# Two-layer trunk with FFN, RWKV, causal attention and cross-attention

A Trainium2 kernel in Tile, and a series of changes to it. Each change is traced through the code, then its result is given.

The kernel runs two layers on 512 tokens of width 1024, with feed-forward blocks around a mixer and a cross-attention. Projections through `three` split each operand into two float32r parts and sum three matmuls in PSUM. In the mixer, four head pairs pass through `rwkv_scaled`, `rwkv_inverse` and `rwkv_states`, which handle eight chunks of 64 tokens; work for pair `hp + 1` is traced before `rwkv_states` of pair `hp`, so the two can overlap. `TagPool` gives every tag one slot unless its dictionary names more. Tile orders the engines by tracked reads and writes and lets a slot pass on once every access to its earlier tile is done.

## The inputs

The reference program's inputs, by name, type and shape:

~~~text
x: float32 [1, 512, 1024]
mem: float32 [1, 256, 1024]
positions: int32 [1, 512]
ffn1_norm: float32 [2, 1024]
ffn1_w_in: float32 [2, 1024, 5632]
ffn1_w_out: float32 [2, 2816, 1024]
mix_norm: float32 [2, 1024]
mix_w_in: float32 [2, 1024, 3364]
mix_w_out: float32 [2, 1024, 1024]
fox_f_bias: float32 [2, 4]
fox_q_gain: float32 [2, 64]
fox_k_gain: float32 [2, 64]
moba_q_gain: float32 [2, 64]
moba_k_gain: float32 [2, 64]
rwkv_mu: float32 [2, 1824]
rwkv_w0: float32 [2, 512]
rwkv_w2: float32 [2, 64, 512]
rwkv_a0: float32 [2, 512]
rwkv_a2: float32 [2, 64, 512]
rwkv_g2: float32 [2, 160, 512]
rwkv_k_k: float32 [2, 512]
rwkv_k_a: float32 [2, 512]
rwkv_r_k: float32 [2, 8, 64]
rwkv_ln_w: float32 [2, 512]
rwkv_ln_b: float32 [2, 512]
xattn_norm: float32 [2, 1024]
xattn_mem_norm: float32 [2, 1024]
xattn_w_q: float32 [2, 1024, 512]
xattn_w_kv: float32 [2, 1024, 1024]
xattn_q_gain: float32 [2, 128]
xattn_k_gain: float32 [2, 128]
xattn_w_out: float32 [2, 512, 1024]
ffn2_norm: float32 [2, 1024]
ffn2_w_in: float32 [2, 1024, 5632]
ffn2_w_out: float32 [2, 2816, 1024]
~~~

## The kernel

This version passes the check below. Parts that the changes do not touch are left out, as marked.

~~~python
import numpy as np
import concourse.bass as bass
from concourse import mybir
from concourse.masks import make_identity
F32 = mybir.dt.float32
F32R = mybir.dt.float32r
BF16 = mybir.dt.bfloat16
I32 = mybir.dt.int32
AF = mybir.ActivationFunctionType
ALU = mybir.AluOpType
AX = mybir.AxisListType
PSUM = bass.MemoryType.PSUM
P = 128
D = 1024
KC = D // P
S = 512
NT = S // P
DEPTH = 2
FF = 2816
EPS = 1e-6
Z_R = 772 + 768
Z_LO = Z_R + 3 * 512
DECAY = float(np.exp(-0.5))
GN_EPS = 64e-5
INV_FREQ = [1.0, 0.1939227432012558, 0.03760603070259094, 0.007292664609849453, 0.0014142135623842478,
            0.00027424818836152554, 5.3182957344688475e-05, 1.0313385246263351e-05]
TWO_PI = 2 * np.pi
MAGIC = 1.5 * 2.0 ** 23
SAFE_PI = float(np.nextafter(np.float32(np.pi), np.float32(0)))
def _pi_parts():
    a = float(np.round(TWO_PI * 2 ** 6) / 2 ** 6)
    b = float(np.round((TWO_PI - a) * 2 ** 18) / 2 ** 18)
    return a, b, float(np.float32(TWO_PI - a - b))
PI_PARTS = _pi_parts()
_INS = ['x', 'mem', 'positions', 'ffn1_norm', 'ffn1_w_in', 'ffn1_w_out', 'mix_norm', 'mix_w_in', 'mix_w_out',
# ... lines 36 to 39 left out
H = (slice(0, 64), slice(64, 128))
def c3(ap):
    return ap.rearrange("p (c t) -> p c t", c=8)
def f32(ap):
    return ap.bitcast(F32)
class TagPool:
    def __init__(self, pool, bufs):
        self.pool, self.bufs = pool, bufs
    def tile(self, shape, dtype, name, tag):
        return self.pool.tile(shape, dtype, name=name, tag=tag, bufs=self.bufs.get(tag, 1))
class Trunk:
    def __init__(self, tc, ins, out):
        self.tc, self.nc, self.ins, self.out = tc, tc.nc, ins, out
    def load_raw(self, src, kc, cols, dst=None, off=0):
        if dst is None:
            dst = self.wpool.tile([P, KC * 256], F32, name="wraw", tag="wraw")
        v = dst[:, :kc * cols].rearrange("p (k n) -> p k n", k=kc)
        self.nc.sync.dma_start(v, src.rearrange("(k p) n -> p k n", p=P))
        return v
    def split(self, v, gain=None):
        nc = self.nc
        a, n = v.shape[1], v.shape[2]
        hi = self.wpool.tile([P, 1024], F32R, name="whi", tag="whi")
        lo = self.wpool.tile([P, 1024], F32R, name="wlo", tag="wlo")
        hv = hi[:, :a * n].rearrange("p (a n) -> p a n", a=a)
        lv = lo[:, :a * n].rearrange("p (a n) -> p a n", a=a)
        nc.scalar.activation(hv, v, AF.Copy)
        nc.vector.tensor_sub(lv, v, f32(hv))
        return hv, lv
    def three(self, ps, lh, ll, rh, rl, start, stop):
        mm = self.nc.tensor.matmul
        mm(ps, lh, rh, start=start, stop=False)
        mm(ps, lh, rl, start=False, stop=False)
        mm(ps, ll, rh, start=False, stop=stop)
    def setup(self, const):
        nc, ins = self.nc, self.ins
        self.ident = const.tile([P, P], F32, name="ident")
        make_identity(nc, self.ident)
        self.ones = const.tile([P, P], F32, name="ones")
# ... lines 79 to 89 left out
        self.params = const.tile([P, DEPTH, n], F32, name="params")
    def load_params(self, pool, pspool):
        nc, ins = self.nc, self.ins
        n = self.nparam
        for l in range(DEPTH):
            st = pool.tile([P, P], F32, name="pstage", tag="pstage")
# ... lines 96 to 106 left out
            ps = pspool.tile([P, 512], F32, name="psx", tag="st")
            nc.tensor.transpose(ps[:, :n], st[:n, :], self.ident[:n, :n])
            nc.vector.tensor_copy(self.params[:, l, :], ps[:, :n])
    def par(self, name, l, i=0):
        o = self.poff[name] + i
        return self.params[:, l, o:o + 1]
    def load_x(self, pool, pspool):
        nc = self.nc
        xin = self.ins['x'][0]
        toks = []
        for t in range(NT):
            xt = pool.tile([P, D], F32, name="xtok", tag="xtok")
            nc.sync.dma_start(xt, xin[t * P:(t + 1) * P, :])
            toks.append(xt)
        return toks
    def x_in_chunk(self, toks, pspool, m):
        nc = self.nc
        ps = pspool.tile([P, 512], F32, name="psx", tag="st")
        for t in range(NT):
            nc.tensor.transpose(ps[:, t * P:(t + 1) * P], toks[t][:, m * P:(m + 1) * P], self.ident)
        nc.vector.tensor_copy(self.x[:, m, :], ps)
    def norm_begin(self, name, l, pool):
        self.nrm = (name, l, pool)
        self.xh = self.xg.tile([P, KC, S], F32R, name="xh", tag="xh")
        self.xl = self.xg.tile([P, KC, S], F32R, name="xl", tag="xl")
        self.sqacc = pool.tile([P, S], F32, name="sqacc", tag="sqacc")
    def norm_chunk(self, m, pspool):
# ... lines 134 to 142 left out
        sq = pool.tile([P, S], F32, name="sq", tag="sq")
# ... lines 144 to 147 left out
        ps = pspool.tile([P, 512], F32, name="psx", tag="st")
# ... lines 149 to 152 left out
        ms = self.small.tile([P, NT], F32, name="ms", tag="ms")
        nc.vector.tensor_scalar(ms, ps[:, :NT], 1.0 / D, EPS, op0=ALU.mult, op1=ALU.add)
        self.rs = self.small.tile([P, NT], F32, name="rs", tag="rs")
        self.rsqrt(self.rs, ms)
        psb = pspool.tile([P, 512], F32, name="psx", tag="st")
        for t in range(NT):
            nc.tensor.transpose(psb[:, t * P:(t + 1) * P], self.rs[:, t:t + 1].to_broadcast([P, P]), self.ident)
        self.rsb = self.small.tile([P, S], F32, name="rsb", tag="rsb")
        nc.scalar.activation(self.rsb, psb, AF.Copy)
    def rsqrt(self, out, in_):
        self.nc.gpsimd.tensor_tensor(out, in_, self.mhalf.to_broadcast(list(in_.shape)), op=ALU.pow)
    def project_out(self, pspool, chunks, w, coef, after=None):
        nc = self.nc
        kc = w.shape[0] // P
        for u in range(4):
            raw = self.load_raw(w[:, u * 256:(u + 1) * 256], kc, 256)
            for j in range(2):
                m = 2 * u + j
                wh, wl = self.split(raw[:, :, j * P:(j + 1) * P])
                ps = pspool.tile([P, 512], F32, name="acc", tag="acc")
# ... lines 173 to 178 left out
    def ffn(self, ap, sp, hpool, l, which, nxt):
# ... lines 180 to 183 left out
        for first, nu in ((0, 4), (4, 4), (8, 3)):
            chunks = []
            for u in range(first, first + nu):
                raws = [self.load_raw(w_in[:, o + u * 256:o + (u + 1) * 256], KC, 256) for o in (0, FF)]
                for j in range(2):
                    pss = []
                    for raw in raws:
                        wh, wl = self.split(raw[:, :, j * P:(j + 1) * P])
                        ps = ap.tile([P, 512], F32, name="acc", tag="acc")
# ... lines 193 to 195 left out
                    g = hpool.tile([P, S], F32, name="g", tag="g")
                    nc.vector.tensor_tensor(g, pss[0], rsb, op=ALU.mult)
                    nc.scalar.activation(g, g, AF.Silu)
                    up = hpool.tile([P, S], F32, name="up", tag="up")
                    nc.vector.tensor_tensor(up, pss[1], rsb, op=ALU.mult)
                    nc.gpsimd.tensor_tensor(up, up, g, op=ALU.mult)
                    th = hpool.tile([P, S], F32R, name="th", tag="th")
                    tl = hpool.tile([P, S], F32R, name="tl", tag="tl")
# ... lines 204 to 208 left out
                    def after(m):
                        self.store_chunk(sp, hpool, m)
                else:
                    self.norm_begin(*nxt, hpool)
                    def after(m):
                        self.norm_chunk(m, sp)
            self.project_out(ap, chunks, w_out[first * 256:(first + nu) * 256, :], 0.5, after)
    def store_chunk(self, pspool, pool, m):
        nc = self.nc
        ps = pspool.tile([P, 512], F32, name="psx", tag="st")
        for t in range(NT):
            nc.tensor.transpose(ps[:, t * P:(t + 1) * P], self.x[:, m, t * P:(t + 1) * P], self.ident)
        o = pool.tile([P, S], F32, name="o", tag="g")
        nc.vector.tensor_copy(o, ps)
        nc.sync.dma_start(self.out[0].rearrange("(t p) d -> p t d", p=P)[:, :, m * P:(m + 1) * P],
                          o.rearrange("p (t d) -> p t d", t=NT))
    def make_masks(self, const, tmp):
        nc = self.nc
        self.mhalf = const.tile([P, 1], F32, name="mhalf")
        nc.vector.memset(self.mhalf, -0.5)
        self.blk = const.tile([P, P], F32, name="blk")
# ... lines 230 to 232 left out
        self.upper = const.tile([P, P], F32, name="upper")
        nc.gpsimd.affine_select(out=self.upper, in_=self.ones, pattern=[[1, P]], compare_op=ALU.is_ge, fill=0.0,
                                base=0, channel_multiplier=-1)
        self.gmask = const.tile([P, 2, 64], F32, name="gmask")
# ... lines 237 to 241 left out
        self.lmask = const.tile([P, 64], F32, name="lmask")
        t1 = tmp.tile([P, 64], F32, name="lmask1", tag="lmask1", bufs=1)
# ... lines 244 to 251 left out
        self.id64 = const.tile([P, 64], F32, name="id64")
        nc.vector.tensor_copy(self.id64[0:64, :], self.ident[0:64, 0:64])
        nc.vector.tensor_copy(self.id64[64:128, :], self.ident[64:128, 64:128])
        self.id16 = const.tile([P, 16, 16], F32, name="id16")
# ... lines 256 to 258 left out
        self.cmask = const.tile([P, S], BF16, name="cmask")
        nc.vector.memset(self.cmask, 1.0)
        nc.vector.memset(c3(self.cmask)[:, :, 0:1], 0.0)
        self.identb = const.tile([P, P], BF16, name="identb")
        nc.vector.tensor_copy(self.identb, self.ident)
        self.maskb = const.tile([P, P], BF16, name="maskb")
        zb = tmp.tile([P, P], BF16, name="zb", tag="zb", bufs=1)
# ... lines 266 to 268 left out
    def make_scratch(self, tmp):
        z = tmp.tile([P, S], F32, name="zs", tag="zs", bufs=1)
        self.nc.gpsimd.memset(z, 0.0)
        self.scA = [self.tc.dram_tile([2, 8, 64, 64], F32, name=f"scA{i}") for i in range(2)]
        self.scP = [self.tc.dram_tile([2, 8, 64, 64], F32, name=f"scP{i}") for i in range(2)]
        for sc in self.scP:
            self.nc.gpsimd.dma_start(sc.rearrange("h c s t -> (h c s t)").rearrange("(p n) -> p n", p=P), z)
    def derive_params(self, const):
        nc = self.nc
        d = self.dpar = const.tile([P, DEPTH, 13], F32, name="dpar")
        for l in range(DEPTH):
            for o, name in ((0, 'rwkv_w0'), (4, 'rwkv_a0')):
                nc.vector.tensor_scalar(d[:, l, o:o + 4], self.params[:, l, self.poff[name]:self.poff[name] + 4], 0.5, None,
                                        op0=ALU.mult)
            o = self.poff['rwkv_k_a']
            nc.vector.tensor_scalar(d[:, l, 8:12], self.params[:, l, o:o + 4], -1.0, 1.0, op0=ALU.mult, op1=ALU.add)
            nc.vector.tensor_copy(d[:, l, 12:13], self.par('fox_q_gain', l))
            nc.vector.tensor_scalar(d[0:64, l, 12:13], self.par('fox_q_gain', l)[0:64], 0.125, None, op0=ALU.mult)
    def rope_tables(self, const, pool, pspool):
        nc = self.nc
        pi = pool.tile([NT, P], I32, name="posi", tag="posi")
        nc.scalar.dma_start(pi, self.ins['positions'][0].rearrange("(t p) -> t p", p=P))
        pf = pool.tile([NT, P], F32, name="posf", tag="posf")
        nc.vector.tensor_copy(pf, pi)
        ps = pspool.tile([P, 512], F32, name="psx", tag="st")
        nc.tensor.transpose(ps[:, :NT], pf, self.ident[:NT, :NT])
        pos = pool.tile([P, NT], F32, name="pos", tag="pos")
        nc.vector.tensor_copy(pos, ps[:, :NT])
        ang = pool.tile([P, NT, 8], F32, name="ang", tag="ang")
        for i, f in enumerate(INV_FREQ):
            nc.vector.tensor_scalar(ang[:, :, i], pos, f, None, op0=ALU.mult)
        k = pool.tile([P, NT, 8], F32, name="kk", tag="kr")
        r = pool.tile([P, 2, NT, 8], F32, name="rr", tag="rr")
# ... lines 302 to 311 left out
        self.sc = const.tile([P, 2, NT, 8], F32, name="sc")
        nc.scalar.activation(self.sc, r, AF.Sin)
    def zproj(self, pspool, wh, wl, m):
        ps = pspool.tile([P, 512], F32, name="acc", tag="acc")
        for k in range(KC):
            self.three(ps[:m], wh[:, k, :], wl[:, k, :], self.xh[:, k, :], self.xl[:, k, :], k == 0, k == KC - 1)
        return ps
    def shift(self, ps, m, mu, out):
        nc = self.nc
        z = self.rw.tile([P, S + 1], F32, name="zt", tag="zt")
        nc.gpsimd.memset(z[:m, 0:1], 0.0)
        nc.vector.tensor_tensor(z[:m, 1:], ps[:m], self.rsb[:m], op=ALU.mult)
        nc.gpsimd.tensor_tensor(out, z[:m, 0:S], z[:m, 1:], op=ALU.subtract)
        nc.vector.scalar_tensor_tensor(out, out, mu, z[:m, 1:], op0=ALU.mult, op1=ALU.add)
    def rwkv_prep(self, l, ap):
        nc, rw = self.nc, self.rw
        w = self.ins['mix_w_in'][l]
        raw = self.load_raw(w[:, Z_LO:Z_LO + 256], KC, 256)
        rawb = self.wpool.tile([P, KC * 256], F32, name="wraw", tag="wraw")[:, :KC * 36].rearrange("p (k n) -> p k n", k=KC)
        nc.sync.dma_start(rawb[:, :, 0:32], w[:, Z_LO + 256:Z_LO + 288].rearrange("(k p) n -> p k n", p=P))
        nc.sync.dma_start(rawb[:, :, 32:36], w[:, 768:772].rearrange("(k p) n -> p k n", p=P))
        self.tw = rw.tile([P, S], F32, name="tw", tag="tw")
        ps = self.zproj(ap, *self.split(raw[:, :, 0:P]), P)
        self.shift(ps, P, self.par('rwkv_mu', l, 12), self.tw)
        nc.scalar.activation(self.tw[0:64], self.tw[0:64], AF.Tanh)
        self.gs = []
        for i, m in ((0, P), (1, 32)):
            g = rw.tile([P, S], F32, name=f"gs{i}", tag=f"gs{i}")
            if i == 0:
                ps = self.zproj(ap, *self.split(raw[:, :, P:2 * P]), P)
            else:
                ps = self.zproj(ap, *self.split(rawb), 36)
                self.fox_gates(l, ps, ap)
            self.shift(ps, m, self.par('rwkv_mu', l, 13 + i)[:m], g[:m])
            nc.scalar.activation(g[:m], g[:m], AF.Tanh, scale=0.5)
            nc.vector.tensor_scalar(g[:m], g[:m], 0.5, 0.5, op0=ALU.mult, op1=ALU.add)
            self.gs.append(g)
    def fox_gates(self, l, ps, ap):
        nc, rw = self.nc, self.rw
        fb = rw.tile([P, 1], F32, name="fb", tag="fb")
        with nc.allow_non_contiguous_dma(reason="four biases"):
            nc.scalar.dma_start(fb[32:36, :], self.ins['fox_f_bias'][l].unsqueeze(1))
        fz = rw.tile([P, S], F32, name="fz", tag="e")
        nc.vector.tensor_tensor(fz[32:36], ps[32:36], self.rsb[32:36], op=ALU.mult)
        nc.vector.tensor_scalar(fz[32:36], fz[32:36], fb[32:36], None, op0=ALU.add)
        pf = ap.tile([P, 512], F32, name="acc", tag="acc")
        for t in range(NT):
            nc.tensor.transpose(pf[:, t * 4:t * 4 + 4], fz[32:36, t * P:(t + 1) * P], self.ident[32:36, 32:36])
        f = rw.tile([P, 16], F32, name="f", tag="f")
        nc.vector.tensor_copy(f, pf[:, :16])
        e = rw.tile([P, 16], F32, name="fe", tag="fe")
        nc.vector.scalar_tensor_tensor(e, f, -1.0, f, op0=ALU.mult, op1=ALU.min)
        nc.scalar.activation(e, e, AF.Exp)
        q = rw.tile([P, 16], F32, name="fq", tag="fq")
# ... lines 366 to 368 left out
        t2 = rw.tile([P, 16], F32, name="ft", tag="ft")
# ... lines 370 to 376 left out
        pc = ap.tile([P, 512], F32, name="acc", tag="acc")
# ... lines 378 to 383 left out
        nc.vector.tensor_copy(qk[:, :, 0:4, 64], c)
        nc.gpsimd.memset(qk[:, :, 0:4, 65:66], 1.0)
        nc.gpsimd.memset(qk[:, :, 4:8, 64:65], 1.0)
        nc.vector.tensor_scalar(qk[:, :, 4:8, 65], c, -1.0, None, op0=ALU.mult)
    def rwkv_z(self, l, hp, ap):
        w, rw = self.ins['mix_w_in'][l], self.rw
        krv = []
        for i, nm in ((1, "k"), (0, "r"), (2, "v")):
            raw = self.load_raw(w[:, Z_R + i * 512 + hp * P:Z_R + i * 512 + hp * P + P], KC, P)
            pz = self.zproj(ap, *self.split(raw), P)
            out = rw.tile([P, S], F32, name="z" + nm, tag="z" + nm)
            self.shift(pz, P, self.par('rwkv_mu', l, 4 * i + hp), out)
            krv.append(out)
        return krv
    def rwkv_scaled(self, l, hp, krv, rp):
        nc, rw = self.nc, self.rw
        mm, tr = nc.tensor.matmul, nc.tensor.transpose
        ch = slice(hp * P, hp * P + P)
        k, r, v = krv
        st = {"v": v}
        def ps():
            return rp.tile([P, 512], F32, name="el", tag="el")
        def e():
            return rw.tile([P, S], F32, name="e", tag="e")
        lw = rw.tile([P, P], F32, name="lw", tag="lw")
        nc.scalar.dma_start(lw[0:64, :], self.ins['rwkv_w2'][l][:, ch])
        nc.scalar.dma_start(lw[64:128, :], self.ins['rwkv_a2'][l][:, ch])
        kkg = self.par('rwkv_k_k', l, hp)
        sq = e()
        nc.scalar.activation(sq, k, AF.Square, scale=kkg)
        pn = ps()
        for t in range(NT):
            mm(pn[:, 2 * t:2 * t + 2], sq[:, t * P:(t + 1) * P], self.blk[:, 63:65], start=True, stop=True)
        rn = rw.tile([P, 8], F32, name="rn", tag="rn")
        nc.vector.tensor_scalar(rn, pn[:, :8], 1e-24, None, op0=ALU.max)
        self.rsqrt(rn, rn)
        pw = ps()
        mm(pw, lw[0:64, :], self.tw[0:64, :], start=True, stop=True)
        ld = e()
        nc.scalar.activation(ld, pw, AF.Tanh, scale=0.5, bias=self.dpar[:, l, hp:hp + 1])
        nc.vector.tensor_scalar(ld, ld, -0.5 * DECAY, -0.5 * DECAY, op0=ALU.mult, op1=ALU.add)
        L = e()
        nc.vector.tensor_tensor_scan(L, self.cmask, ld, 0.0, op0=ALU.mult, op1=ALU.add)
        Dt = rw.tile([P, 8, 65], F32, name="Dt", tag="Dt")
        nc.gpsimd.memset(Dt[:, :, 0:1], 1.0)
        nc.scalar.activation(Dt[:, :, 1:65], c3(L), AF.Exp)
        Di = rw.tile([P, S], F32, name="Di", tag="Di")
        nc.scalar.activation(Di, L, AF.Exp, scale=-1.0)
        DC = st["DC"] = rw.tile([P, 8, 1], F32, name="DC", tag="DC")
        nc.vector.tensor_copy(DC, Dt[:, :, 64:65])
        pa = ps()
        mm(pa, lw[64:128, :], self.tw[64:128, :], start=True, stop=True)
        a = rw.tile([P, S], F32, name="a", tag="a")
        nc.scalar.activation(a, pa, AF.Tanh, scale=0.5, bias=self.dpar[:, l, 4 + hp:5 + hp])
        nc.vector.tensor_scalar(a, a, 0.5, 0.5, op0=ALU.mult, op1=ALU.add)
        rx = e().rearrange("p (g d) -> p g d", g=8)
        nc.vector.tensor_copy(rx, rn.unsqueeze(2).to_broadcast([P, 8, 64]))
        pb = ps()
        for t in range(NT):
# ... lines 443 to 445 left out
        u = e()
        nc.vector.tensor_scalar(u, a, self.par('rwkv_k_a', l, hp), self.dpar[:, l, 8 + hp:9 + hp], op0=ALU.mult, op1=ALU.add)
        nc.gpsimd.tensor_tensor(k, k, u, op=ALU.mult)
        nc.vector.tensor_tensor(a, a, kk, op=ALU.mult)
        b = a
        E = st["E"] = rw.tile([P, 8, 2, 64], F32, name="E", tag="E")
        B = st["B"] = rw.tile([P, 8, 2, 64], F32, name="B", tag="B")
# ... lines 453 to 456 left out
        for h in range(2):
            nc.scalar.activation(E[H[h], :, 1 - h, :], c3(v[H[h]]), AF.Copy)
        R = st["R"] = rw.tile([P, 8, 64], F32, name="R", tag="R")
        nc.vector.tensor_tensor(R, c3(r), Dt[:, :, 1:65], op=ALU.mult)
        nc.vector.scalar_tensor_tensor(r, r, self.par('rwkv_r_k', l, hp), k, op0=ALU.mult, op1=ALU.mult)
        pbn = ps()
        mm(pbn, self.blk, r, start=True, stop=True)
        nc.vector.tensor_tensor(v, v, pbn, op=ALU.mult)
        return st
    def rwkv_inverse(self, l, hp, st, rp):
        nc, rw = self.nc, self.rw
        mm, tr = nc.tensor.matmul, nc.tensor.transpose
        E, B, R, DC = st["E"], st["B"], st["R"], st["DC"]
        def ps(c=8):
            return rp.tile([P, 512], F32, name="t1", tag="t1").rearrange("p (c t) -> p c t", c=c)
        G = st["G"] = rw.tile([P, 2, 8, 64], F32, name="G", tag="G")
        for h in range(2):
            pg = ps()
            for c in range(8):
                mm(pg[:, c, :], B[H[h], c].rearrange("p a b -> p (a b)"), E[H[h], c, h, :], start=True, stop=True)
            nc.vector.tensor_tensor(G[:, h], pg, self.gmask[:, 0:1, :].to_broadcast([P, 8, 64]), op=ALU.mult)
        scA, scP = self.scA[hp % 2], self.scP[hp % 2]
        for h in range(2):
            nc.sync.dma_start(scA[h].rearrange("c s t -> s c t"), G[H[h], h])
        A = rw.tile([64, 16, 16], F32, name="A16", tag="A16")
        for q in range(4):
            d = slice(16 * q, 16 * q + 16)
            nc.sync.dma_start(A[d], scA.rearrange("h c s t -> (h c) s t")[:, d, d])
        I = rw.tile([64, 16, 16], F32, name="P16", tag="P16")
        tmp = rw.tile([64, 16, 16], F32, name="T16", tag="T16")
        nc.vector.tensor_copy(I, self.id16[0:64])
        for u in range(15, 0, -1):
            n = 16 - u
            nc.vector.tensor_tensor(tmp[:, 0:u, 0:n], A[:, 0:u, u:u + 1].to_broadcast([64, u, n]),
                                    I[:, u:u + 1, u:16].to_broadcast([64, u, n]), op=ALU.mult)
            nc.vector.tensor_tensor(I[:, 0:u, u:16], I[:, 0:u, u:16], tmp[:, 0:u, 0:n], op=ALU.subtract)
        for q in range(4):
            d = slice(16 * q, 16 * q + 16)
            nc.sync.dma_start(scP.rearrange("h c s t -> (h c) s t")[:, d, d], I[d])
        Pf = st["Pf"] = rw.tile([P, 8, 64], F32, name="Pf", tag="Pf")
        for h in range(2):
            nc.sync.dma_start(Pf[H[h]], scP[h].rearrange("c s t -> s c t"))
        yield
        N = st["N"] = rw.tile([P, 2, 8, 64], F32, name="N", tag="N")
        for h in range(2):
            pg = ps()
            for c in range(8):
                mm(pg[:, c, :], B[H[h], c].rearrange("p a b -> p (a b)"), R[H[h], c, :], start=True, stop=True)
            nc.vector.tensor_tensor(N[:, h], pg, self.gmask[:, 1:2, :].to_broadcast([P, 8, 64]), op=ALU.mult)
        B2 = B.rearrange("p c a b -> p c (a b)")
        nc.gpsimd.tensor_tensor(B2, B2, DC.to_broadcast([P, 8, P]), op=ALU.mult)
        BT = st["BT"] = rw.tile([P, 8, P], F32, name="BT", tag="BT")
        self.rwkv_rows(BT, B, ps)
        KV = st["KV"] = rw.tile([P, 8, P], F32, name="KV", tag="KV")
        self.rwkv_rows(KV, E, ps)
        px = ps()
        for c in range(8):
            for h in range(2):
                o = H[1 - h]
                mm(px[H[h], c, :], G[o, h, c, :], KV[o, c, H[h]], start=True, stop=True)
        X = st["X"] = rw.tile([P, 8, 64], F32, name="X", tag="X")
        nc.scalar.activation(X, px, AF.Copy)
        def tk():
            return rw.tile([P, 8, 64], F32, name="tk1", tag="tk1")
        A1 = tk()
        for h in range(2):
            nc.gpsimd.tensor_tensor(A1[H[h]], G[H[h], h], self.lmask[H[h]].unsqueeze(1).to_broadcast([64, 8, 64]), op=ALU.mult)
        p0 = ps()
        for c in range(8):
            for h in range(2):
                mm(p0[H[h], c, :], Pf[H[h], c, :], self.id64[H[h]], start=True, stop=True)
        Tf = tk()
        nc.scalar.activation(Tf, p0, AF.Copy)
        p1 = ps()
        for c in range(8):
            for h in range(2):
                mm(p1[H[h], c, :], A1[H[h], c, :], Tf[H[h], c, :], start=True, stop=True)
        V1 = tk()
        nc.scalar.activation(V1, p1, AF.Copy)
        p3 = ps()
        for c in range(8):
            for h in range(2):
                b0 = slice(64 * h, 64 * h + 32)
                mm(p3[b0, c, 0:32], Pf[b0, c, 0:32], V1[b0, c, 0:32], start=True, stop=True)
        p2 = ps()
        for c in range(8):
            for h in range(2):
                mm(p2[H[h], c, :], V1[H[h], c, :], Pf[H[h], c, :], start=True, stop=True)
        for h in range(2):
            b0 = slice(64 * h, 64 * h + 32)
            nc.vector.tensor_tensor(Tf[b0, :, 0:32], Tf[b0, :, 0:32], p3[b0, :, 0:32], op=ALU.subtract)
        nc.vector.tensor_tensor(Pf, Pf, p2, op=ALU.subtract)
        p4 = ps(16)
        V2 = rw.tile([P, 8, 32], F32, name="V2", tag="V2")
        for h in range(2):
            b0, b1 = slice(64 * h, 64 * h + 32), slice(64 * h + 32, 64 * h + 64)
            for c in range(8):
                mm(p4[b1, c, :], G[b0, h, c, 32:64], Tf[b0, c, 0:32], start=True, stop=True)
            nc.scalar.activation(V2[b1], p4[b1, 0:8], AF.Copy)
        p5 = ps(16)
        for h in range(2):
            b0, b1 = slice(64 * h, 64 * h + 32), slice(64 * h + 32, 64 * h + 64)
            for c in range(8):
                mm(p5[b0, c, :], V2[b1, c, :], Pf[b1, c, 32:64], start=True, stop=True)
            nc.scalar.activation(Pf[b0, :, 32:64], p5[b0, 0:8], AF.Copy, scale=-1.0)
    def rwkv_rows(self, dst, src, ps):
        for q in range(2):
            pk = ps(4)
            for c in range(4):
                self.nc.tensor.transpose(pk[:, c, :], src[:, 4 * q + c].rearrange("p a b -> p (a b)"), self.ident)
            self.nc.scalar.activation(dst[:, 4 * q:4 * q + 4], pk, AF.Copy)
    def rwkv_states(self, l, hp, st, rp):
        nc, rw = self.nc, self.rw
        mm, tr = nc.tensor.matmul, nc.tensor.transpose
        R, DC, N, BT, KV, X, Pf, bv = (st[n] for n in ("R", "DC", "N", "BT", "KV", "X", "Pf", "v"))
        ch = slice(hp * P, hp * P + P)
        g2 = rw.tile([P, 2, P], F32, name="g2", tag="g2")
        nc.sync.dma_start(g2[:, 0, :], self.ins['rwkv_g2'][l][0:P, ch])
        nc.sync.dma_start(g2[0:32, 1, :], self.ins['rwkv_g2'][l][P:160, ch])
        def ps(c=8):
            return rp.tile([P, 512], F32, name="t2", tag="t2").rearrange("p (c t) -> p c t", c=c)
        def tk():
            return rw.tile([P, 8, 64], F32, name="tk2", tag="tk2")
        pw1 = ps()
        for c in range(8):
            for h in range(2):
                mm(pw1[H[h], c, :], Pf[H[h], c, :], KV[H[h], c, H[h]], start=True, stop=True)
        W1 = tk()
        nc.scalar.activation(W1, pw1, AF.Copy)
        pw2 = ps()
        for c in range(8):
            for h in range(2):
                mm(pw2[H[h], c, :], Pf[H[h], c, :], X[H[h], c, :], start=True, stop=True)
        for h in range(2):
            nc.scalar.activation(KV[H[h], :, H[h]], pw2[H[h]], AF.Copy, scale=-1.0)
        Ac = tk()
        nc.gpsimd.tensor_tensor(Ac, self.id64.unsqueeze(1).to_broadcast([P, 8, 64]), DC.to_broadcast([P, 8, 64]), op=ALU.mult)
        pA = ps()
        for c in range(8):
            for h in range(2):
                mm(pA[H[h], c, :], W1[H[h], c, :], BT[H[h], c, H[h]], start=True, stop=True)
        nc.vector.tensor_tensor(Ac, Ac, pA, op=ALU.subtract)
        pR = ps()
        for c in range(8):
            for h in range(2):
                mm(pR[H[h], c, :], W1[H[h], c, :], N[H[h], h, c, :], start=True, stop=True)
        Rc = tk()
        nc.vector.tensor_tensor(Rc, R, pR, op=ALU.subtract)
        St = tk()
        pS = ps()
        for c in range(7):
            for h in range(2):
                mm(pS[H[h], c, :], BT[:, c, H[h]], KV[:, c, H[h]], start=True, stop=c == 0)
            if c:
                for h in range(2):
                    mm(pS[H[h], c, :], Ac[H[h], c, :], St[H[h], c, :], start=False, stop=True)
            nc.vector.tensor_copy(St[:, c + 1, :], pS[:, c, :])
        yc, y2 = tk(), tk()
        sm = rw.tile([P, 2, 2, NT], F32, name="sm", tag="sm")
        yc5 = yc.rearrange("p (t h) d -> p h t d", h=2)
        for h in range(2):
            pY = ps()
            for c in range(8):
                o = pY[H[c % 2], c // 2, :]
                mm(o, N[:, h, c, :], KV[:, c, H[h]], start=True, stop=c == 0)
                if c:
                    mm(o, Rc[H[h], c, :], St[H[h], c, :], start=False, stop=True)
            nc.vector.tensor_reduce(sm[:, 0, h], pY[:, 0:NT], axis=AX.X, op=ALU.add)
            nc.vector.tensor_scalar(sm[:, 0, h], sm[:, 0, h], 1.0 / 64, None, op0=ALU.mult)
            nc.vector.tensor_tensor(yc5[:, h], pY[:, 0:NT], sm[:, 0, h].unsqueeze(2).to_broadcast([P, NT, 64]), op=ALU.subtract)
        nc.scalar.activation(y2, yc, AF.Square)
        var = rw.tile([P, 8], F32, name="var", tag="var")
        nc.vector.tensor_reduce(var, y2, axis=AX.X, op=ALU.add)
        nc.vector.tensor_scalar(var, var, 1.0 / 64, GN_EPS, op0=ALU.mult, op1=ALU.add)
        self.rsqrt(var, var)
        nc.vector.tensor_tensor(yc, yc, var.unsqueeze(2).to_broadcast([P, 8, 64]), op=ALU.mult)
        pyt = ps(1)[:, 0, :]
        for t in range(NT):
            tr(pyt[:, t * P:(t + 1) * P], yc[:, 2 * t:2 * t + 2, :].rearrange("p a b -> p (a b)"), self.ident)
        out = self.yr[:, hp, :]
        nc.scalar.activation(out, pyt, AF.Identity, scale=self.par('rwkv_ln_w', l, hp), bias=self.par('rwkv_ln_b', l, hp))
        nc.gpsimd.tensor_tensor(out, out, bv, op=ALU.add)
        pgt = ps(1)[:, 0, :]
        mm(pgt, g2[:, 0, :], self.gs[0], start=True, stop=False)
        mm(pgt, g2[0:32, 1, :], self.gs[1][0:32], start=False, stop=True)
        nc.vector.tensor_tensor(out, out, pgt, op=ALU.mult)
    def ztok(self, w, col, us, ap, sink):
        for u in us:
            raw = self.load_raw(w[:, col + u * 256:col + (u + 1) * 256], KC, 256)
            parts = [self.split(raw[:, 4 * i:4 * i + 4, :]) for i in range(2)]
            pss = [ap.tile([P, 512], F32, name="acc", tag="acc") for _ in range(2)]
# ... lines 648 to 659 left out
    def qkv(self, l, col, us, ap, qk, vt):
        nc = self.nc
        def sink(t, ps, lo, hi):
            i = lo // 256
            dst = vt[:, t, :] if i == 2 else qk[:, t, 4 * i:4 * i + 4, 0:64]
            nc.scalar.activation(dst, ps if i == 2 else ps.rearrange("p (h d) -> p h d", h=4), AF.Copy,
                                 scale=self.rs[:, t:t + 1])
        self.ztok(self.ins['mix_w_in'][l], col, us, ap, sink)
    def head_rms(self, at, q3, n, d):
        nc = self.nc
        sq = at.tile([P, 512], F32, name="hsq", tag="hsq")
        sq3 = sq[:, :n * d].rearrange("p (n d) -> p n d", n=n)
        nc.gpsimd.tensor_tensor(sq3, q3, q3, op=ALU.mult)
        r = at.tile([P, 8], F32, name="hr", tag="hr")
        nc.vector.tensor_reduce(r[:, :n], sq3, axis=AX.X, op=ALU.add)
        nc.vector.tensor_scalar(r[:, :n], r[:, :n], 1.0 / d, EPS, op0=ALU.mult, op1=ALU.add)
        self.rsqrt(r[:, :n], r[:, :n])
        nc.vector.tensor_tensor(q3, q3, r[:, :n].unsqueeze(2).to_broadcast([P, n, d]), op=ALU.mult)
    def rope(self, at, q, t):
        nc = self.nc
        x = q[:, :, 0:16].rearrange("p h (a b) -> p h a b", a=2)
        cs = at.tile([P, 2, 8, 2, 8], F32, name="cs", tag="cs")
        for i in range(2):
            f = self.sc[:, 1 - i, t, :].unsqueeze(1).unsqueeze(1).to_broadcast([P, 8, 2, 8])
            nc.vector.tensor_tensor(cs[:, i], x, f, op=ALU.mult)
        nc.vector.tensor_tensor(x[:, :, 0, :], cs[:, 0, :, 0, :], cs[:, 1, :, 1, :], op=ALU.subtract)
        nc.vector.tensor_tensor(x[:, :, 1, :], cs[:, 0, :, 1, :], cs[:, 1, :, 0, :], op=ALU.add)
    def softmax_pt(self, at, bp, sp, n, scale=1.0):
        nc = self.nc
        mx = at.tile([P, 2], F32, name="mx", tag="mx")
        nc.vector.tensor_reduce(mx, sp[:, :, :n], axis=AX.X, op=ALU.max)
        nc.vector.tensor_scalar(mx, mx, -scale, None, op0=ALU.mult)
        p = at.tile([P, 2, S], F32, name="p", tag="p")
        sm = at.tile([P, 2], F32, name="sm", tag="sm")
# ... lines 694 to 696 left out
        pT = at.tile([P, 2, S], F32, name="pT", tag="pT")
        for h in range(2):
            nc.vector.tensor_scalar(p[:, h, :n], p[:, h, :n], sm[:, h:h + 1], None, op0=ALU.mult)
            pt = bp.tile([P, 512], F32, name="pt", tag="pt")
# ... lines 701 to 707 left out
    def causal(self, l, at, bp, qk, vt, d, y0, prep):
        nc = self.nc
        mm = nc.tensor.matmul
        kT = at.tile([P, 4, S], F32, name="kT", tag="kT")
        for t in range(NT):
            self.head_rms(at, qk[:, t, :, 0:64], 8, 64)
            gq, gk = prep(t)
            qT = at.tile([P, 4, P], F32, name="qT", tag="qT")
            for i in range(2):
                ps = bp.tile([P, 512], F32, name="acc", tag="acc")
# ... lines 718 to 727 left out
            po = bp.tile([P, 512], F32, name="po", tag="po")
            for pr in range(2):
                sp = bp.tile([P, 2, 512], F32, name="sp", tag="sp")
# ... lines 731 to 742 left out
    def mem_kv(self, l, kv, at, bp):
        nc = self.nc
        self.mkT = kv.tile([P, 4, 256], F32, name="mkT", tag="mkT")
        self.mv = kv.tile([P, 2, 512], F32, name="mv", tag="mv")
        mt = at.tile([P, 2, D], F32, name="mt", tag="mt")
        mh = at.tile([P, KC, 256], F32R, name="mh", tag="mh")
        ml = at.tile([P, KC, 256], F32R, name="ml", tag="ml")
        ms = at.tile([P, 2], F32, name="mms", tag="mms")
# ... lines 751 to 756 left out
        for k in range(0, KC, 2):
            ps = bp.tile([P, 512], F32, name="acc", tag="acc")
# ... lines 759 to 768 left out
        for u in range(4):
            raw = self.load_raw(w[:, u * 256:(u + 1) * 256], KC, 256)
            ps = bp.tile([P, 512], F32, name="acc", tag="acc")
# ... lines 772 to 782 left out
        for t in range(2):
            self.head_rms(at, kt[:, t, :].rearrange("p (h d) -> p h d", h=4), 4, P)
            ps = bp.tile([P, 512], F32, name="acc", tag="acc")
# ... lines 786 to 789 left out
    def xattn(self, l, xp, ap, bp):
        nc = self.nc
        mm = nc.tensor.matmul
        q = xp.tile([P, NT, 512], F32, name="xq", tag="xq")
        def sink(t, ps, lo, hi):
            nc.scalar.activation(q[:, t, lo:hi], ps, AF.Copy, scale=self.rs[:, t:t + 1])
        self.ztok(self.ins['xattn_w_q'][l], 0, range(2), ap, sink)
        oh = xp.tile([P, 4, S], F32R, name="oh", tag="oh")
        ol = xp.tile([P, 4, S], F32R, name="ol", tag="ol")
        for t in range(NT):
            self.head_rms(xp, q[:, t, :].rearrange("p (h d) -> p h d", h=4), 4, P)
            ps = bp.tile([P, 512], F32, name="pt", tag="pt")
            for h in range(4):
                nc.tensor.transpose(ps[:, h * P:(h + 1) * P], q[:, t, h * P:(h + 1) * P], self.ident)
            qT = xp.tile([P, 512], F32, name="xqT", tag="xqT")
            nc.scalar.activation(qT, ps, AF.Copy, scale=self.par('xattn_q_gain', l))
            po = bp.tile([P, 512], F32, name="po", tag="po")
            for pr in range(2):
                sp = bp.tile([P, 2, 512], F32, name="sp", tag="sp")
                for i in range(2):
                    h = 2 * pr + i
                    mm(sp[:, i, :256], qT[:, h * P:(h + 1) * P], self.mkT[:, h, :], start=True, stop=True)
                pT = self.softmax_pt(xp, bp, sp, 256, scale=P ** -0.5)
                for i in range(2):
# ... lines 814 to 816 left out
            src = po.rearrange("p (h q) -> p h q", h=4)
            nc.scalar.activation(oh[:, :, t * P:(t + 1) * P], src, AF.Copy)
            nc.vector.tensor_tensor(ol[:, :, t * P:(t + 1) * P], src, f32(oh[:, :, t * P:(t + 1) * P]), op=ALU.subtract)
        return oh, ol
    def mixer_and_xattn(self, l):
        tc, nc = self.tc, self.nc
        def sb(name, bufs=1):
            return tc.tile_pool(name=name, bufs=bufs, reuse_waits="tile")
        def pp(name, bufs=1):
            return tc.tile_pool(name=name, bufs=bufs, space=PSUM, reuse_waits="tile")
        with sb("raw") as raw:
            self.fqk = raw.tile([P, NT, 8, 66], F32, name="fqk", tag="fqk")
            mqk = raw.tile([P, NT, 8, 64], F32, name="mqk", tag="mqk")
            fv = raw.tile([P, NT, 256], F32, name="fv", tag="fv")
            mv = raw.tile([P, NT, 256], F32, name="mvv", tag="mvv")
            self.yr = raw.tile([P, 4, S], F32, name="yr", tag="yr")
            with sb("rw") as rw_, pp("zp", 2) as ap, pp("rp", 1) as rp_:
                rp = TagPool(rp_, {"el": 1, "t1": 2, "t2": 3})
                self.rw = TagPool(rw_, {"e": 3, "tk1": 2, "tk2": 4, "zv": 2, "Pf": 2, "DC": 2})
                self.rwkv_prep(l, ap)
                fox = lambda *us: self.qkv(l, 0, us, ap, self.fqk, fv)
                moba = lambda *us: self.qkv(l, 772, us, ap, mqk, mv)
                st, inv = {}, {}
                def scaled(hp):
                    st[hp] = self.rwkv_scaled(l, hp, self.rwkv_z(l, hp, ap), rp)
                    inv[hp] = self.rwkv_inverse(l, hp, st[hp], rp)
                    next(inv[hp])
                def rest(hp):
                    for _ in inv[hp]:
                        pass
                fill = [lambda: fox(0, 1), lambda: (fox(2), moba(0)), lambda: moba(1, 2)]
                scaled(0)
                rest(0)
                for hp in range(4):
                    if hp < 3:
                        scaled(hp + 1)
                    self.rwkv_states(l, hp, st[hp], rp)
                    if hp < 3:
                        fill[hp]()
                        rest(hp + 1)
            with sb("kv") as kv:
                with sb("yy") as yy:
                    self.yh = yy.tile([P, KC, S], F32R, name="yh", tag="yh")
                    self.yl = yy.tile([P, KC, S], F32R, name="yl", tag="yl")
                    with tc.tile_pool(name="bp", bufs=1, space=PSUM, reuse_waits="tile") as bp_:
                        bp = TagPool(bp_, {"acc": 2, "pt": 1, "po": 1, "sp": 2})
                        with sb("at") as at:
                            gm = at.tile([P, 2, 64], F32, name="gm", tag="gm")
                            for i, nm in enumerate(('moba_q_gain', 'moba_k_gain')):
                                nc.scalar.dma_start(gm[:, i, :], self.ins[nm][l].unsqueeze(0).to_broadcast([P, 64]))
                            nc.vector.tensor_scalar(gm[:, 0, :], gm[:, 0, :], 0.125, None, op0=ALU.mult)
                            self.causal(l, at, bp, self.fqk, fv, 66, 0,
                                        lambda t: (self.dpar[0:66, l, 12:13], self.par('fox_k_gain', l)[0:66]))
                            for j in range(4):
                                nc.scalar.activation(self.yh[:, 2 + j, :], self.yr[:, j, :], AF.Copy)
                                nc.gpsimd.tensor_tensor(self.yl[:, 2 + j, :], self.yr[:, j, :], f32(self.yh[:, 2 + j, :]), op=ALU.subtract)
                            def prep(t):
                                for i in range(2):
                                    v = mqk[:, t, 4 * i:4 * i + 4, :]
                                    nc.vector.tensor_tensor(v, v, gm[:, i, :].unsqueeze(1).to_broadcast([P, 4, 64]), op=ALU.mult)
                                self.rope(at, mqk[:, t], t)
                                return 1.0, None
# ... lines 879 to 881 left out
                    with sb("sq") as sqp, pp("wo", 4) as ap, pp("wos", 2) as sp:
                        self.norm_begin('xattn_norm', l, sqp)
                        self.project_out(ap, [(k, self.yh[:, k, :], self.yl[:, k, :]) for k in (2, 3, 4, 5, 0, 1, 6, 7)],
                                         self.ins['mix_w_out'][l], 1.0, lambda m: self.norm_chunk(m, sp))
                with sb("xp") as xp:
                    with pp("xa", 1) as xa_, pp("xb", 1) as xb_:
# ... lines 888 to 894 left out
    def run(self):
        tc, nc = self.tc, self.nc
        with tc.tile_pool(name="const", bufs=1) as const, tc.tile_pool(name="xg", bufs=1) as self.xg, \
                tc.tile_pool(name="small", bufs=1) as self.small, tc.tile_pool(name="w", bufs=1) as wp:
            self.wpool = TagPool(wp, {"wraw": 2, "whi": 3, "wlo": 3})
            self.setup(const)
            self.x = const.tile([P, KC, S], F32, name="x")
            with tc.tile_pool(name="ld", bufs=4, reuse_waits="tile") as ld, \
                    tc.tile_pool(name="ldp", bufs=2, space=PSUM, reuse_waits="tile") as ldp:
# ... lines 904 to 913 left out
            for l in range(DEPTH):
                for which in ('ffn1', 'ffn2'):
# ... lines 916 to 918 left out
                    with tc.tile_pool(name="h", bufs=1, reuse_waits="tile") as hp_, \
                            tc.tile_pool(name="fp", bufs=6, space=PSUM, reuse_waits="tile") as fp, \
                            tc.tile_pool(name="fps", bufs=2, space=PSUM, reuse_waits="tile") as fps:
                        self.ffn(fp, fps, TagPool(hp_, {"g": 2, "up": 2, "th": 10, "tl": 10}), l, which, nxt)
def kernel(**inputs):
# ... lines 924 to 928 left out
    for name in _INS:
        a = np.ascontiguousarray(inputs[name])
        arrays[f"in_{name}_dram"] = a
        ins[name] = nc.dram_tensor(f"in_{name}_dram", a.shape, mybir.dt.from_np(a.dtype), kind="ExternalInput").ap()
    out = nc.dram_tensor("out_0_dram", (1, S, D), F32, kind="ExternalOutput").ap()
# ... lines 934 to 938 left out
~~~

## The check

Each version is built for the chip and then run in the instruction-level simulator with its race detector on. The run must end, and the outputs must be finite and agree with the reference within bounds. A version can fail by a data race (a PSUM bank conflict among them), a semaphore race, a deadlock, NaN or inf, wrong values, a read of memory that it has not written, or a refusal by the build. The simulator fills memory that was never written with NaN and refuses most reads of bytes that still belong to an earlier tile. Tile gives a tile its slot at its first write; tiles of one tag take their slots in the order in which the code first writes them, while other ready work may be reordered; a deadlock over slots is found when the kernel is built.

## Change 1, to the kernel above

~~~diff
--- before.py
+++ after.py
@@ -600,8 +600,7 @@
         for c in range(8):
             for h in range(2):
                 mm(pR[H[h], c, :], W1[H[h], c, :], N[H[h], h, c, :], start=True, stop=True)
-        Rc = tk()
-        nc.vector.tensor_tensor(Rc, R, pR, op=ALU.subtract)
+        nc.vector.tensor_tensor(R, R, pR, op=ALU.subtract)
         St = tk()
         pS = ps()
         for c in range(7):
@@ -620,7 +619,7 @@
                 o = pY[H[c % 2], c // 2, :]
                 mm(o, N[:, h, c, :], KV[:, c, H[h]], start=True, stop=c == 0)
                 if c:
-                    mm(o, Rc[H[h], c, :], St[H[h], c, :], start=False, stop=True)
+                    mm(o, R[H[h], c, :], St[H[h], c, :], start=False, stop=True)
             nc.vector.tensor_reduce(sm[:, 0, h], pY[:, 0:NT], axis=AX.X, op=ALU.add)
             nc.vector.tensor_scalar(sm[:, 0, h], sm[:, 0, h], 1.0 / 64, None, op0=ALU.mult)
             nc.vector.tensor_tensor(yc5[:, h], pY[:, 0:NT], sm[:, 0, h].unsqueeze(2).to_broadcast([P, NT, 64]), op=ALU.subtract)
~~~

The change writes the difference of R and pR back into R, drops the separate tile Rc, and lets the second matmul into pY read R. Two things are to be checked: whether every read that needs the old R comes before the overwrite, and whether the single R slot, now held until the pY matmuls, can pass to the next pair's R without a cycle of waits.

The old R is read by the matmuls into pg that form N, with operand `R[H[h], c, :]`, and by the subtraction itself. The N matmuls stand after `yield`, and `rest(0)` or `rest(hp + 1)` traces them before that pair's `rwkv_states`. The pR matmuls read W1 and N. Tile holds the overwrite behind the N matmuls, and each element is read and written at one index, so pY then reads the difference that Rc held.

`bufs.get(tag, 1)` gives R one slot, and `scaled(hp + 1)` precedes `rwkv_states`, so the next R waits for the last pY matmul. That matmul's chain reads N, BT, KV and X, whose next tiles are written in `rest(hp + 1)`, and Pf and DC, with two slots each.

Its new tiles use t2, tk2 and sm, while `rwkv_scaled` draws PSUM from el and `rwkv_inverse` from t1. W1, Ac, St and yc fill four tk2 slots; y2 takes W1's, free after the pR matmuls. No step towards pY waits for the next R.

Verdict: it passes the check.

Result: the version passed the check.

## Change 2, on top of change 1

~~~diff
--- before.py
+++ after.py
@@ -408,6 +408,9 @@
         lw = rw.tile([P, P], F32, name="lw", tag="lw")
         nc.scalar.dma_start(lw[0:64, :], self.ins['rwkv_w2'][l][:, ch])
         nc.scalar.dma_start(lw[64:128, :], self.ins['rwkv_a2'][l][:, ch])
+        g2 = st["g2"] = rw.tile([P, 2, P], F32, name="g2", tag="g2")
+        nc.scalar.dma_start(g2[:, 0, :], self.ins['rwkv_g2'][l][0:P, ch])
+        nc.scalar.dma_start(g2[0:32, 1, :], self.ins['rwkv_g2'][l][P:160, ch])
         kkg = self.par('rwkv_k_k', l, hp)
         sq = e()
         nc.scalar.activation(sq, k, AF.Square, scale=kkg)
@@ -448,7 +451,7 @@
         nc.gpsimd.tensor_tensor(k, k, u, op=ALU.mult)
         nc.vector.tensor_tensor(a, a, kk, op=ALU.mult)
         b = a
-        E = st["E"] = rw.tile([P, 8, 2, 64], F32, name="E", tag="E")
+        E = st["E"] = rw.tile([P, 8, 2, 64], F32, name="E", tag="EF")
         B = st["B"] = rw.tile([P, 8, 2, 64], F32, name="B", tag="B")
         for h in range(2):
             nc.vector.tensor_tensor(E[H[h], :, h, :], c3(kk[H[h]]), Dt[H[h], :, 0:64], op=ALU.mult)
@@ -466,7 +469,7 @@
     def rwkv_inverse(self, l, hp, st, rp):
         nc, rw = self.nc, self.rw
         mm, tr = nc.tensor.matmul, nc.tensor.transpose
-        E, B, R, DC = st["E"], st["B"], st["R"], st["DC"]
+        E, B = st["E"], st["B"]
         def ps(c=8):
             return rp.tile([P, 512], F32, name="t1", tag="t1").rearrange("p (c t) -> p c t", c=c)
         G = st["G"] = rw.tile([P, 2, 8, 64], F32, name="G", tag="G")
@@ -496,26 +499,8 @@
         Pf = st["Pf"] = rw.tile([P, 8, 64], F32, name="Pf", tag="Pf")
         for h in range(2):
             nc.sync.dma_start(Pf[H[h]], scP[h].rearrange("c s t -> s c t"))
-        yield
-        N = st["N"] = rw.tile([P, 2, 8, 64], F32, name="N", tag="N")
-        for h in range(2):
-            pg = ps()
-            for c in range(8):
-                mm(pg[:, c, :], B[H[h], c].rearrange("p a b -> p (a b)"), R[H[h], c, :], start=True, stop=True)
-            nc.vector.tensor_tensor(N[:, h], pg, self.gmask[:, 1:2, :].to_broadcast([P, 8, 64]), op=ALU.mult)
-        B2 = B.rearrange("p c a b -> p c (a b)")
-        nc.gpsimd.tensor_tensor(B2, B2, DC.to_broadcast([P, 8, P]), op=ALU.mult)
-        BT = st["BT"] = rw.tile([P, 8, P], F32, name="BT", tag="BT")
-        self.rwkv_rows(BT, B, ps)
         KV = st["KV"] = rw.tile([P, 8, P], F32, name="KV", tag="KV")
         self.rwkv_rows(KV, E, ps)
-        px = ps()
-        for c in range(8):
-            for h in range(2):
-                o = H[1 - h]
-                mm(px[H[h], c, :], G[o, h, c, :], KV[o, c, H[h]], start=True, stop=True)
-        X = st["X"] = rw.tile([P, 8, 64], F32, name="X", tag="X")
-        nc.scalar.activation(X, px, AF.Copy)
         def tk():
             return rw.tile([P, 8, 64], F32, name="tk1", tag="tk1")
         A1 = tk()
@@ -568,15 +553,29 @@
     def rwkv_states(self, l, hp, st, rp):
         nc, rw = self.nc, self.rw
         mm, tr = nc.tensor.matmul, nc.tensor.transpose
-        R, DC, N, BT, KV, X, Pf, bv = (st[n] for n in ("R", "DC", "N", "BT", "KV", "X", "Pf", "v"))
-        ch = slice(hp * P, hp * P + P)
-        g2 = rw.tile([P, 2, P], F32, name="g2", tag="g2")
-        nc.sync.dma_start(g2[:, 0, :], self.ins['rwkv_g2'][l][0:P, ch])
-        nc.sync.dma_start(g2[0:32, 1, :], self.ins['rwkv_g2'][l][P:160, ch])
+        E, B, R, DC, G, KV, Pf, g2, bv = (st[n] for n in ("E", "B", "R", "DC", "G", "KV", "Pf", "g2", "v"))
         def ps(c=8):
             return rp.tile([P, 512], F32, name="t2", tag="t2").rearrange("p (c t) -> p c t", c=c)
         def tk():
             return rw.tile([P, 8, 64], F32, name="tk2", tag="tk2")
+        N = rw.tile([P, 2, 8, 64], F32, name="N", tag="N")
+        for h in range(2):
+            pg = ps()
+            for c in range(8):
+                mm(pg[:, c, :], B[H[h], c].rearrange("p a b -> p (a b)"), R[H[h], c, :], start=True, stop=True)
+            nc.vector.tensor_tensor(N[:, h], pg, self.gmask[:, 1:2, :].to_broadcast([P, 8, 64]), op=ALU.mult)
+        F = rw.tile([P, 8, 2, 64], F32, name="F", tag="EF")
+        nc.gpsimd.tensor_tensor(F.rearrange("p c a b -> p c (a b)"), B.rearrange("p c a b -> p c (a b)"),
+                                DC.to_broadcast([P, 8, P]), op=ALU.mult)
+        BT = rw.tile([P, 8, P], F32, name="BT", tag="BT")
+        self.rwkv_rows(BT, F, ps)
+        px = ps()
+        for c in range(8):
+            for h in range(2):
+                o = H[1 - h]
+                mm(px[H[h], c, :], G[o, h, c, :], KV[o, c, H[h]], start=True, stop=True)
+        X = tk()
+        nc.scalar.activation(X, px, AF.Copy)
         pw1 = ps()
         for c in range(8):
             for h in range(2):
@@ -831,28 +830,26 @@
             self.yr = raw.tile([P, 4, S], F32, name="yr", tag="yr")
             with sb("rw") as rw_, pp("zp", 2) as ap, pp("rp", 1) as rp_:
                 rp = TagPool(rp_, {"el": 1, "t1": 2, "t2": 3})
-                self.rw = TagPool(rw_, {"e": 3, "tk1": 2, "tk2": 4, "zv": 2, "Pf": 2, "DC": 2})
+                self.rw = TagPool(rw_, {"e": 3, "tk1": 2, "tk2": 3, "zv": 2, "G": 2, "Pf": 2, "DC": 2})
                 self.rwkv_prep(l, ap)
                 fox = lambda *us: self.qkv(l, 0, us, ap, self.fqk, fv)
                 moba = lambda *us: self.qkv(l, 772, us, ap, mqk, mv)
-                st, inv = {}, {}
-                def scaled(hp):
+                st = {}
+                def begin(hp):
                     st[hp] = self.rwkv_scaled(l, hp, self.rwkv_z(l, hp, ap), rp)
-                    inv[hp] = self.rwkv_inverse(l, hp, st[hp], rp)
-                    next(inv[hp])
-                def rest(hp):
-                    for _ in inv[hp]:
-                        pass
-                fill = [lambda: fox(0, 1), lambda: (fox(2), moba(0)), lambda: moba(1, 2)]
-                scaled(0)
-                rest(0)
-                for hp in range(4):
-                    if hp < 3:
-                        scaled(hp + 1)
-                    self.rwkv_states(l, hp, st[hp], rp)
-                    if hp < 3:
-                        fill[hp]()
-                        rest(hp + 1)
+                    self.rwkv_inverse(l, hp, st[hp], rp)
+                begin(0)
+                fox(0)
+                begin(1)
+                self.rwkv_states(l, 0, st[0], rp)
+                fox(1, 2)
+                begin(2)
+                self.rwkv_states(l, 1, st[1], rp)
+                moba(0, 1)
+                begin(3)
+                self.rwkv_states(l, 2, st[2], rp)
+                moba(2)
+                self.rwkv_states(l, 3, st[3], rp)
             with sb("kv") as kv:
                 with sb("yy") as yy:
                     self.yh = yy.tile([P, KC, S], F32R, name="yh", tag="yh")
~~~

The change moves N, BT and X into rwkv_states, puts the scaled B in a tile F sharing tag EF with E, loads g2 in rwkv_scaled, and reorders the calls. Two things are to be checked: whether the next pair's g2 load can await its single slot without blocking rwkv_states, and whether EF can pass from the next pair's E to this pair's F without a cycle.

The tag g2 has one slot. `begin(1)` traces pair 1's load before `self.rwkv_states(l, 0, st[0], rp)`, where the matmuls into pgt read pair 0's g2 last. Pair 1's g2 is read in pair 1's own `rwkv_states`, and other ready work may pass the waiting load. This wait ends whenever pair 0's states end.

EF also has one slot, and its first writes come in the order pair 0's E, pair 1's E, pair 0's F. Pair 0's E is last read by `self.rwkv_rows(KV, E, ps)` in `rwkv_inverse`, so the slot passes to pair 1's E. Pair 0's F must then wait for that E's readers, among them the pg matmuls for pair 1's G.

Those matmuls also read pair 1's B. The tag B has one slot, held by pair 0's B until its last readers: the N matmuls and the `nc.gpsimd.tensor_tensor` that writes F. F waits for E, E's readers for the new B, the new B for the old B, and the old B for F. The circle is closed.

Verdict: it deadlocks.

Result: the version deadlocked.

~~~text
DeadlockException: Deadlock detected!
Tile g2_3425 (needed by I-3426, InstDMACopy from kernel.py::412) is waiting for a slot of tag 'g2' (without tag= or offset=, a tile's tag is its name) of pool 'rw' (bufs=1); all of that tag's slots are held by g2_2940.
Tile Dt_4266 (needed by I-4267, InstMemset from kernel.py::431) is waiting for a slot of tag 'Dt' (without tag= or offset=, a tile's tag is its name) of pool 'rw' (bufs=1); all of that tag's slots are held by Dt_3445.
Tile zt_4201 (needed by I-4202, InstMemset from kernel.py::322) is waiting for a slot of tag 'zt' (without tag= or offset=, a tile's tag is its name) of pool 'rw' (bufs=1); all of that tag's slots are held by zt_4164.
[cut]
~~~

## Change 3, on top of change 1

~~~diff
--- before.py
+++ after.py
@@ -448,7 +448,7 @@
         nc.gpsimd.tensor_tensor(k, k, u, op=ALU.mult)
         nc.vector.tensor_tensor(a, a, kk, op=ALU.mult)
         b = a
-        E = st["E"] = rw.tile([P, 8, 2, 64], F32, name="E", tag="E")
+        E = st["E"] = rw.tile([P, 8, 2, 64], F32, name="E", tag="EF")
         B = st["B"] = rw.tile([P, 8, 2, 64], F32, name="B", tag="B")
         for h in range(2):
             nc.vector.tensor_tensor(E[H[h], :, h, :], c3(kk[H[h]]), Dt[H[h], :, 0:64], op=ALU.mult)
@@ -466,7 +466,7 @@
     def rwkv_inverse(self, l, hp, st, rp):
         nc, rw = self.nc, self.rw
         mm, tr = nc.tensor.matmul, nc.tensor.transpose
-        E, B, R, DC = st["E"], st["B"], st["R"], st["DC"]
+        E, B = st["E"], st["B"]
         def ps(c=8):
             return rp.tile([P, 512], F32, name="t1", tag="t1").rearrange("p (c t) -> p c t", c=c)
         G = st["G"] = rw.tile([P, 2, 8, 64], F32, name="G", tag="G")
@@ -496,26 +496,8 @@
         Pf = st["Pf"] = rw.tile([P, 8, 64], F32, name="Pf", tag="Pf")
         for h in range(2):
             nc.sync.dma_start(Pf[H[h]], scP[h].rearrange("c s t -> s c t"))
-        yield
-        N = st["N"] = rw.tile([P, 2, 8, 64], F32, name="N", tag="N")
-        for h in range(2):
-            pg = ps()
-            for c in range(8):
-                mm(pg[:, c, :], B[H[h], c].rearrange("p a b -> p (a b)"), R[H[h], c, :], start=True, stop=True)
-            nc.vector.tensor_tensor(N[:, h], pg, self.gmask[:, 1:2, :].to_broadcast([P, 8, 64]), op=ALU.mult)
-        B2 = B.rearrange("p c a b -> p c (a b)")
-        nc.gpsimd.tensor_tensor(B2, B2, DC.to_broadcast([P, 8, P]), op=ALU.mult)
-        BT = st["BT"] = rw.tile([P, 8, P], F32, name="BT", tag="BT")
-        self.rwkv_rows(BT, B, ps)
         KV = st["KV"] = rw.tile([P, 8, P], F32, name="KV", tag="KV")
         self.rwkv_rows(KV, E, ps)
-        px = ps()
-        for c in range(8):
-            for h in range(2):
-                o = H[1 - h]
-                mm(px[H[h], c, :], G[o, h, c, :], KV[o, c, H[h]], start=True, stop=True)
-        X = st["X"] = rw.tile([P, 8, 64], F32, name="X", tag="X")
-        nc.scalar.activation(X, px, AF.Copy)
         def tk():
             return rw.tile([P, 8, 64], F32, name="tk1", tag="tk1")
         A1 = tk()
@@ -568,7 +550,7 @@
     def rwkv_states(self, l, hp, st, rp):
         nc, rw = self.nc, self.rw
         mm, tr = nc.tensor.matmul, nc.tensor.transpose
-        R, DC, N, BT, KV, X, Pf, bv = (st[n] for n in ("R", "DC", "N", "BT", "KV", "X", "Pf", "v"))
+        E, B, R, DC, G, KV, Pf, bv = (st[n] for n in ("E", "B", "R", "DC", "G", "KV", "Pf", "v"))
         ch = slice(hp * P, hp * P + P)
         g2 = rw.tile([P, 2, P], F32, name="g2", tag="g2")
         nc.sync.dma_start(g2[:, 0, :], self.ins['rwkv_g2'][l][0:P, ch])
@@ -577,6 +559,24 @@
             return rp.tile([P, 512], F32, name="t2", tag="t2").rearrange("p (c t) -> p c t", c=c)
         def tk():
             return rw.tile([P, 8, 64], F32, name="tk2", tag="tk2")
+        N = rw.tile([P, 2, 8, 64], F32, name="N", tag="N")
+        for h in range(2):
+            pg = ps()
+            for c in range(8):
+                mm(pg[:, c, :], B[H[h], c].rearrange("p a b -> p (a b)"), R[H[h], c, :], start=True, stop=True)
+            nc.vector.tensor_tensor(N[:, h], pg, self.gmask[:, 1:2, :].to_broadcast([P, 8, 64]), op=ALU.mult)
+        F = rw.tile([P, 8, 2, 64], F32, name="F", tag="EF")
+        nc.gpsimd.tensor_tensor(F.rearrange("p c a b -> p c (a b)"), B.rearrange("p c a b -> p c (a b)"),
+                                DC.to_broadcast([P, 8, P]), op=ALU.mult)
+        BT = rw.tile([P, 8, P], F32, name="BT", tag="BT")
+        self.rwkv_rows(BT, F, ps)
+        px = ps()
+        for c in range(8):
+            for h in range(2):
+                o = H[1 - h]
+                mm(px[H[h], c, :], G[o, h, c, :], KV[o, c, H[h]], start=True, stop=True)
+        X = tk()
+        nc.scalar.activation(X, px, AF.Copy)
         pw1 = ps()
         for c in range(8):
             for h in range(2):
@@ -831,28 +831,26 @@
             self.yr = raw.tile([P, 4, S], F32, name="yr", tag="yr")
             with sb("rw") as rw_, pp("zp", 2) as ap, pp("rp", 1) as rp_:
                 rp = TagPool(rp_, {"el": 1, "t1": 2, "t2": 3})
-                self.rw = TagPool(rw_, {"e": 3, "tk1": 2, "tk2": 4, "zv": 2, "Pf": 2, "DC": 2})
+                self.rw = TagPool(rw_, {"e": 3, "tk1": 2, "tk2": 3, "zv": 2, "G": 2, "Pf": 2, "DC": 2})
                 self.rwkv_prep(l, ap)
                 fox = lambda *us: self.qkv(l, 0, us, ap, self.fqk, fv)
                 moba = lambda *us: self.qkv(l, 772, us, ap, mqk, mv)
-                st, inv = {}, {}
-                def scaled(hp):
+                st = {}
+                def begin(hp):
                     st[hp] = self.rwkv_scaled(l, hp, self.rwkv_z(l, hp, ap), rp)
-                    inv[hp] = self.rwkv_inverse(l, hp, st[hp], rp)
-                    next(inv[hp])
-                def rest(hp):
-                    for _ in inv[hp]:
-                        pass
-                fill = [lambda: fox(0, 1), lambda: (fox(2), moba(0)), lambda: moba(1, 2)]
-                scaled(0)
-                rest(0)
-                for hp in range(4):
-                    if hp < 3:
-                        scaled(hp + 1)
-                    self.rwkv_states(l, hp, st[hp], rp)
-                    if hp < 3:
-                        fill[hp]()
-                        rest(hp + 1)
+                    self.rwkv_inverse(l, hp, st[hp], rp)
+                begin(0)
+                fox(0)
+                begin(1)
+                self.rwkv_states(l, 0, st[0], rp)
+                fox(1, 2)
+                begin(2)
+                self.rwkv_states(l, 1, st[1], rp)
+                moba(0, 1)
+                begin(3)
+                self.rwkv_states(l, 2, st[2], rp)
+                moba(2)
+                self.rwkv_states(l, 3, st[3], rp)
             with sb("kv") as kv:
                 with sb("yy") as yy:
                     self.yh = yy.tile([P, KC, S], F32R, name="yh", tag="yh")
~~~

The change moves N, BT and X into rwkv_states, puts the scaled B in a tile F sharing tag EF with E, gives tk2 three slots and G two, and reorders the calls. Two things are to be checked: whether the next pair's E can release EF before this pair's F needs it, and whether three tk2 slots suffice for X, W1, Ac, St, yc and y2.

`bufs.get(tag, 1)` gives EF one slot. `begin(1)` stands before `self.rwkv_states(l, 0, st[0], rp)`, so EF is first written by pair 0's E, then pair 1's E, then pair 0's F. Pair 0's E ends with `self.rwkv_rows(KV, E, ps)` in its own `rwkv_inverse`, and pair 1's E takes the slot.

Pair 1's E is read by the pg matmuls for G, together with pair 1's B. B has one slot, and pair 0's B keeps it until the instruction that writes F has read it in `rwkv_states`. That instruction waits for EF. So F waits for E, E's readers wait for the new B, the new B waits for the old B, and the old B waits for F: a closed circle.

On tk2, X, W1 and Ac fill three slots. St takes X's after the pw2 matmuls, yc takes W1's after the pR matmuls, and y2 takes Ac's after the pS loop. That count suffices, but pA needs BT, which is transposed from F, so the deadlock over EF stands first.

Verdict: it deadlocks.

Result: the version deadlocked.

~~~text
DeadlockException: Deadlock detected!
Tile g2_4499 (needed by I-4500, InstDMACopy from kernel.py::556) is waiting for a slot of tag 'g2' (without tag= or offset=, a tile's tag is its name) of pool 'rw' (bufs=1); all of that tag's slots are held by g2_3678.
Tile Dt_4260 (needed by I-4261, InstMemset from kernel.py::428) is waiting for a slot of tag 'Dt' (without tag= or offset=, a tile's tag is its name) of pool 'rw' (bufs=1); all of that tag's slots are held by Dt_3439.
Tile zt_4198 (needed by I-4199, InstMemset from kernel.py::322) is waiting for a slot of tag 'zt' (without tag= or offset=, a tile's tag is its name) of pool 'rw' (bufs=1); all of that tag's slots are held by zt_4161.
[cut]
~~~
